# A change to a kernel

A Trainium2 kernel in raw Bass. Each change is traced through the code before it is run; then its result is given, and at the end why.

## The inputs

From the reference program:

~~~python
D_MODEL = 1024
BATCH = 1
SEQ = 256
DEPTH = 1
CHUNK = 64
N_ATTN_HEADS = 8
HEAD_DIM = 64
ATTN_WIDTH = N_ATTN_HEADS * HEAD_DIM
CONV_GROUPS = 8
CONV_WIDTH_CH = 512
CONV_K = 3
Q_BLOCK = 128
FFN_HIDDEN = int(math.ceil(8 * D_MODEL / 3 / 256) * 256)
RMS_EPS = 1e-6
_COLS = [ATTN_WIDTH, ATTN_WIDTH, ATTN_WIDTH, N_ATTN_HEADS,
         CONV_WIDTH_CH, CONV_WIDTH_CH, CONV_WIDTH_CH,
         D_MODEL, D_MODEL]
IN_COLS = sum(_COLS)
_SPLITS = list(np.cumsum(_COLS)[:-1])
MEM_LEN = 256
RET_HEADS = 4
RET_HEAD_DIM = 128
RET_WIDTH = RET_HEADS * RET_HEAD_DIM
DIFF_HEADS = 4
DIFF_HALF_DIM = 64
DIFF_V_DIM = 2 * DIFF_HALF_DIM
DIFF_WIDTH = DIFF_HEADS * DIFF_V_DIM
MIX_WIDTH = RET_WIDTH + DIFF_WIDTH
IN_COLS_2 = 4 * RET_WIDTH + 3 * DIFF_WIDTH
MEM_HEADS = 4
MEM_HEAD_DIM = D_MODEL // MEM_HEADS
D_FF = 2816
CHUNK_2 = 128
EPS = 1e-6
NEG_BIG = -1e30
_drawn_inputs = setup_inputs
def setup_inputs(seed=0):
    out = dict(first_inputs(seed))
    for name, value in second_inputs(seed + 1).items():
        if name != "x":
            out[name + "_2"] = value
    return out
def setup_inputs(seed=0):
    import zlib
    import numpy as np
    out = dict(_drawn_inputs(seed))
    spreads = {}
    factors = {'norm_ffn1_2': 8.0,
     'norm_mix_2': 4.164,
     'ret_norm_2': 8.0,
     'diff_q_norm_2': 8.0,
     'diff_k_norm_2': 8.0,
     'diff_norm_2': 64.0,
     'norm_mem_q_2': 8.0,
     'norm_mem_kv_2': 8.0,
     'mem_q_norm_2': 8.0,
     'mem_k_norm_2': 8.0,
     'norm_ffn2_2': 26.08,
     'norm_out_2': 8.384}
    for name, (base, spread) in spreads.items():
        noise = np.random.default_rng([zlib.crc32(name.encode()), seed]).standard_normal(out[name].shape)
        drawn = base * np.exp(spread * noise) if base else spread * noise
        out[name] = __import__('jax').numpy.asarray(drawn.astype(out[name].dtype))
    for name, factor in factors.items():
        out[name] = (out[name] * factor).astype(out[name].dtype)
    return out
~~~

## The kernel

This version passes the check below. Parts that the changes do not touch are left out, as marked.

~~~python
from contextlib import ExitStack
import concourse.bass as bass
from concourse import mybir
F32 = mybir.dt.float32
F32R = mybir.dt.float32r
ALU = mybir.AluOpType
ACT = mybir.ActivationFunctionType
AX = mybir.AxisListType.X
P = 128
T = 256
D = 1024
KD = D // P
HID = 2816
PAIRS = HID // (2 * P)
CH = 2048
RING = 3
EPS = 1e-6
LAM_INIT = 0.2
Q, K, V, GB, GC, HC, GATE_C, GATE_A = 0, 2, 4, 6, 8, 10, 12, 16
BR0, BR1, OUT1, MEMK = 20, 22, 24, 28
FFN = [32, 67, 128]
# ... lines 22 to 30 left out
def through_banks(chunks, first=0):
# ... lines 32 to 47 left out
ROWS = [N_X0, N_FFN0, N_FFN1, N_MIX2, N_FFN2]
# ... lines 49 to 53 left out
G_FFN1, G_MIX2, G_MEMQ, G_MEMKV, G_FFN2 = 32, 40, 48, 56, 64
CONV, RETN, DIFN, MQN, MKN, DQN, DKN, LAMQ, LAMK, BF = 80, 92, 93, 94, 96, 98, 99, 100, 101, 102
C_ID, C_ONE, C_HALVES, C_TRI, C_CAUSAL, C_END = 0, 128, 256, 384, 640, 896
def build(nc, a, out):
    with ExitStack() as ctx:
        def sb(name, shape, dt=F32):
            return ctx.enter_context(nc.sbuf_tensor(name, shape, dt))
        def sem(name):
            return ctx.enter_context(nc.semaphore(name))
# ... lines 63 to 67 left out
        act_hi, act_lo = act_both[:, :, 0, :], act_both[:, :, 1, :]
        mix_hi = sb("mix_hi", [P, KD, T], F32R)
# ... lines 70 to 76 left out
        rs = sb("rs", [P, T])
        diag = sb("diag", [P, 2, P])
# ... lines 79 to 83 left out
        k_T = sb("k_T", [P, 4, T])
# ... lines 85 to 91 left out
        par = sb("par", [P, P])
# ... lines 93 to 99 left out
        small = sb("small", [P, 160])
        eps_t = sb("eps_t", [P, 1])
        idle = L0[:, 0, :]
# ... lines 103 to 139 left out
        ones = const[:, C_ONE:C_ONE + P]
# ... lines 141 to 143 left out
        eps = eps_t[:, :]
        raw_k = L1[:, :, :].rearrange("p a b -> p (a b)").rearrange("p (t n) -> p t n", t=2)
        square_sums = [norms[:, 4 * n:4 * n + 4] for n in range(10)]
        mean_sq, deviations, factors = ([norms[:, at + 2 * n:at + 2 * n + 2] for n in range(10)] for at in (40, 60, 80))
        q_eps, q_f = small[:, 58:60], small[:, 60:68]
# ... lines 149 to 155 stand in the diff
        nmax, psum_, prec = small[:, 8:24], small[:, 24:40], small[:, 40:56]
        lam, lam_e, lam_p = small[:, 1:2], small[:, 2:4], small[:, 4:6]
        up_banks, gate_banks = (ctx.enter_context(nc.psum_tensor(n, [P, 2, 512], F32)) for n in ("up_banks", "gate_banks"))
        bank = [x[:, i, :] for x in (up_banks, gate_banks) for i in range(2)]
        bank += [ctx.enter_context(nc.psum_tensor(f"bank{i}", [P, 512], F32))[:, :] for i in range(4, 8)]
        pair = [b.rearrange("p (a t) -> p a t", a=2) for b in bank]
        quad = [b.rearrange("p (a t) -> p a t", a=4) for b in bank]
        UP, SUM, AUX, ACC = 0, 2, 3, 4
        gate_halves, up_halves = (x[:, :, :].rearrange("p m (s t) -> p m t s", s=2) for x in (gate_banks, up_banks))
        SCORES, TURN, VALUES = (ACC, ACC + 1, UP, UP + 1), (ACC + 2, SUM, SUM, UP), (ACC + 3, AUX, AUX, UP + 1)
        TURN_Q = (SUM, AUX, ACC, ACC + 1)
        DIFF_OUT, RET_OUT = (ACC + 3, SUM), (SUM, AUX)
# ... lines 168 to 171 left out
        wf_landed, mem_landed, table_landed = sem("wf_landed"), sem("mem_landed"), sem("table_landed")
        landed = [sem(f"landed{i}") for i in range(RING)]
# ... lines 174 to 182 left out
        kscaled_done, k_turned, k_done = sem("kscaled_done"), sem("k_turned"), sem("k_done")
        zeroed, par_turned, par_ready = sem("zeroed"), sem("par_turned"), sem("par_ready")
        x_turned, x_done = sem("x_turned"), sem("x_done")
        act_hi_done, act_lo_done = sem("act_hi_done"), sem("act_lo_done")
# ... lines 187 to 192 stand in the diff
        rn_done, rt_done, rhi_done, rlo_done = sem("rn_done"), sem("rt_done"), sem("rhi_done"), sem("rlo_done")
        wf_hi_done, wf_lo_done = sem("wf_hi_done"), sem("wf_lo_done")
        fz_done, fexp_done, fln_done = sem("fz_done"), sem("fexp_done"), sem("fln_done")
        logf_done, negc_done = sem("logf_done"), sem("negc_done")
        lg_done, lg_free, max_done, exp_done = sem("lg_done"), sem("lg_free"), sem("max_done"), sem("exp_done")
# ... lines 198 to 207 left out
        lam_done, lamx_done = sem("lam_done"), sem("lamx_done")
# ... lines 209 to 215 left out
        w_in, w_in2 = a["w_in"][0], a["w_in_2"][0]
        def wait_read(engine, c):
            engine.wait_ge(up_free_act if c in BY_ACT else up_free, FREED[c])
        def token_result(engine, c, t):
            if t == 0:
                engine.wait_ge(tokens_done, TOKEN_PAIRS.index(c) + 1)
            else:
                engine.wait_ge(used, c + 2)
            return bank[UP + BANK[c + t]]
        def quarter(engine, n, q):
            if q < 3:
                engine.wait_ge(acc_done, 3 * n + q + 1)
            else:
                engine.wait_ge(used, LAST[n])
            return bank[ACC + q]
# ... lines 231 to 237 stand in the diff
                            (G_MEMQ, "norm_mem_q_2"), (G_MEMKV, "norm_mem_kv_2"), (G_FFN2, "norm_ffn2_2")):
                rows(r, KD, a[name][0].rearrange("(k p) -> k p", p=P))
            rows(CONV, 12, a["conv_w"][0].rearrange("j (b p) -> (j b) p", p=P))
            rows(RETN, 1, a["ret_norm_2"])
            rows(DIFN, 1, a["diff_norm_2"])
# ... lines 243 to 252 left out
        def store(engine, t, j):
            cols = slice(512 * j, 512 * j + 512)
            engine.dma_start(out[0, P * t:P * t + P, cols], m_n[:, t, cols]).then_inc(stored, 16)
        @block.sync
        def _(sp):
            def slot(c):
                return c % RING
            def free(c):
                if isinstance(c, int) and c < RING:
                    return
                sp.wait_ge(lo_done, c - RING + 1)
# ... lines 264 to 273 left out
            def wholes(c, w, col, n):
                for i in range(n):
                    whole(c + i, w, col + 256 * i, slot(c + i))
            def norm_rows(name):
                sp.dma_start(gain_rows[:, :], a[name][0:1, :].to_broadcast([P, D])).then_inc(rows_landed, 16)
# ... lines 279 to 281 left out
            def feed_forward(base, w_g, g_col, w_u, u_col, w_d):
                whole(base, w_g, g_col, slot(base))
                whole(base + 1, w_u, u_col, slot(base + 1))
                with sp.Fori(0, PAIRS - 2) as t:
                    c = base + 2 + t * 3
                    whole(c, w_g, t * 256 + (g_col + 256), slot(base + 2))
                    rows(c + 1, w_d, t * 256, 2, 0, D, slot(base + 3))
                    whole(c + 2, w_u, t * 256 + (u_col + 256), slot(base + 4))
                last = base + FFN_CHUNKS - 1
# ... lines 291 to 294 left out
            for half, done in enumerate((half_landed, landed[0])):
                cols = slice(512 * half, 512 * half + 512)
                for t in range(2):
                    sp.dma_start(x_n[:, t, cols], a["x"][0, t * P:t * P + P, cols]).then_inc(x_landed[half], 16)
                sp.dma_start(stage[:, 0, half * CH // 2:(half + 1) * CH // 2].rearrange("p (k n) -> p k n", k=KD // 2),
                             w_in.rearrange("(k p) n -> p k n", p=P)[:, half * KD // 2:(half + 1) * KD // 2, 0:2 * P]
                             ).then_inc(done, 16)
            wholes(Q + 1, w_in, 256, 1)
# ... lines 303 to 310 stand in the diff
                             ).then_inc(table_landed, 16)
            wholes(GB, w_in, 1544, 14)
            for i in range(4):
# ... lines 314 to 346 left out
        def _(pe):
# ... lines 348 to 359 left out
            def up_product(dst, place, hi, lo, ready=None, base=0, halves=False, between=None):
# ... lines 361 to 369 left out
                else:
                    for k in range(KD):
                        if between is not None and k == 2:
                            between()
                        pe.wait_ge(ready, base + k + 1)
# ... lines 375 to 380 left out
            def up(c, hi, lo, ready=None, base=0, between=None):
                up_bank(c)
                up_product(pair[UP + BANK[c]], c % RING, hi, lo, ready, base, between=between)
            def up_tok(c, hi, lo, half, ready=None, base=0, after_group=None):
# ... lines 385 to 388 left out
                for t in range(2):
# ... lines 390 to 394 left out
                    for k in range(4):
                        kk = 4 * half + k
                        if ready is not None and t == 0:
                            pe.wait_ge(ready, base + kk + 1)
# ... lines 399 to 406 left out
            def factor_rows(i, to):
                pe.wait_ge(diag_done, i + 1)
                for t in range(2):
                    mm = pe.matmul(bank[to][:, t * P:t * P + P], ones, diag[:, t, :], start=True, stop=True)
                mm.then_inc(rows_done, 1)
# ... lines 412 to 422 left out
            def logits(g, first, bias):
                qt, b = g // 4, g % 4
                nk = P * (qt + 1)
                if qt:
                    pe.wait_ge(lg_free, first + g - 2)
# ... lines 428 to 456 left out
            def ffn_chunk(c, f, i, first, place):
                pe.wait_ge(ffn_lo_done, i + (f * PAIRS + 1))
                pe.wait_ge(lo_done, c + 1)
                hid_hi, hid_lo = (last_hi, last_lo) if first == "last" else (ffn_hi, ffn_lo)
                wh = w_hi[:, place, :].rearrange("p (k n) -> p k n", k=2)
                wl = w_lo[:, place, :].rearrange("p (k n) -> p k n", k=2)
                down_product(wh, wl, hid_hi, hid_lo, first == "first", acc_done if first == "last" else None,
                             k_done if f == 0 and first == "first" else None)
            def halves_product(banks, place, ready=None, base=0, between=None):
                wh = w_hi[:, place, :].rearrange("p (k n) -> p k n", k=KD)
                wl = w_lo[:, place, :].rearrange("p (k n) -> p k n", k=KD)
                def high(m, k):
                    return pe.matmul(banks[:, m, :], wh[:, k, m * P:m * P + P],
                                     act_both[:, k, :, :].rearrange("p s t -> p (s t)"),
                                     start=k == 0, stop=False, skip_group_check=True)
                def low(m, k):
                    return pe.matmul(banks[:, m, T:2 * T], wl[:, k, m * P:m * P + P], act_both[:, k, 0, :],
# ... lines 474 to 481 stand in the diff
                            mm = low(m, k)
                else:
                    for k in range(KD):
                        if between is not None and k == 2:
                            between()
                        pe.wait_ge(ready, base + k + 1)
                        for m in range(2):
                            high(m, k)
                        for m in range(2):
                            mm = low(m, k)
                mm.then_inc(used, 1)
            def feed_forward(f, prep, norm, banks_before, extra=None, between=None):
                base, n = FFN[f], f * PAIRS
# ... lines 495 to 504 stand in the diff
                    pe.wait_ge(lo_done, c + 1)
                    pe.wait_ge(gate_read, t + (n + 1))
                    halves_product(gate_banks, s[0])
                    if first:
                        pe.wait_ge(rs_done, ROWS.index(norm) + 1)
                    if first and extra is not None:
                        extra()
                    ffn_chunk(c + 1, f, t, first, s[1])
                    pe.wait_ge(lo_done, c + 3)
                    pe.wait_ge(up_read, t + (n + 1))
                    halves_product(up_banks, s[2])
                body(0, "first")
                with pe.Fori(1, PAIRS - 2) as t:
                    body(t, "")
                last = base + FFN_CHUNKS - 1
# ... lines 520 to 524 left out
                halves_product(up_banks, (last - 2) % RING)
                ffn_chunk(last - 1, f, PAIRS - 2, "", (last - 1) % RING)
                ffn_chunk(last, f, PAIRS - 1, "last", last % RING)
                pe.wait_ge(gate_read, n + PAIRS)
            pe.wait_ge(idle_ready, 1)
            for _ in range(10):
                pe.matmul(bank[AUX][:, 0:P], idle, idle, start=True, stop=True)
            pe.wait_ge(ident_landed, 16)
            pe.wait_ge(gain_landed, 16)
            pe.transpose(bank[SUM][:, 0:KD], first_rows[:, :], ident[0:KD, 0:KD]).then_inc(gain_turned, 1)
            for half in range(2):
                pe.wait_ge(x_landed[half], 32)
                for b in (2 * half, 2 * half + 1):
                    for m in range(2):
                        for t in range(2):
# ... lines 540 to 546 stand in the diff
                factor_rows(0, SUM)
            pe.wait_ge(half_lo_done, 1)
# ... lines 549 to 561 stand in the diff
                mm = three(bank[AUX][:, 0:T], wf_hi[:, k, :], wf_lo[:, k, :], act_hi[:, k, :], act_lo[:, k, :],
# ... lines 563 to 568 stand in the diff
            aux(A_LOGF)
            for t in range(2):
                mm = pe.transpose(bank[AUX][:, t * P:t * P + P], logf[:, t * P:t * P + P], ident)
            mm.then_inc(aux_done, 1)
            up(GC, act_hi, act_lo)
            aux(A_CUM)
            pe.matmul(bank[AUX][:, 0:8], tri[:, 0:P], logf_tok[:, 0, 0:8], start=True, stop=True)
            pe.matmul(bank[AUX][:, 8:16], tri[:, P:T], logf_tok[:, 0, 0:8], start=True, stop=False)
            pe.matmul(bank[AUX][:, 8:16], tri[:, 0:P], logf_tok[:, 1, 0:8], start=False, stop=True)
            pe.matmul(bank[AUX][:, T:2 * T], logf_tok[:, 0, :], tri, start=True, stop=False)
            pe.matmul(bank[AUX][:, T + P:2 * T], logf_tok[:, 1, :], tri[:, 0:P],
                      start=False, stop=True).then_inc(aux_done, 1)
            up(GC + 1, act_hi, act_lo)
            up(HC, act_hi, act_lo)
# ... lines 583 to 752 left out
            def out2(j):
                s = slice((4 + 2 * j) % KD, (4 + 2 * j) % KD + 2)
                down(OUT2 + j, mix_hi[:, s, :], mix_lo[:, s, :], j == 0, acc_done if j == 3 else None,
                     between=turn_first if j == 3 else None)
# ... lines 757 to 804 left out
            def mem_output(h):
                pe.wait_ge(mixlo_done, 8 + 2 * h + 2)
                s = slice(2 * h, 2 * h + 2)
                down(OUTM + h, mix_hi[:, s, :], mix_lo[:, s, :], h == 0, acc_done if h == 3 else None,
                     between=(lambda: turn_x(S_FFN2, 0)) if h == 3 else None)
# ... lines 810 to 833 left out
        def _(act):
            copy, table_exp = ACT.Copy, ACT.Exp
            def hi(c):
                place = c % RING
                act.wait_ge(landed[place], 16 * (c // RING + 1))
                if c >= RING:
                    act.wait_ge(used, c - RING + 1)
                act.activation(w_hi[:, place, :], stage[:, place, :], copy).then_inc(hi_done, 1)
            def hi_in_loop(t, first):
                place = first % RING
                act.wait_ge(landed[place], t * 16 + 16 * (first // RING + 1))
                act.wait_ge(used, t * 3 + (first - RING + 1))
                act.activation(w_hi[:, place, :], stage[:, place, :], copy).then_inc(hi_done, 1)
            def gained(gains, col, turned, after, blocks=range(KD)):
                for b in blocks:
                    act.wait_ge(x_turned, 4 * turned + b // 2 + 1)
                    if b == 0 and after:
                        act.wait_ge(used, after)
                    act.activation(act_hi[:, b, :], pair[ACC + b // 2][:, b % 2, :], copy,
                                   scale=gains[:, col + b:col + b + 1]).then_inc(act_hi_done, 1)
            def warm(function):
                act.activation(small[:, 6:7], eps, function)
# ... lines 856 to 867 left out
            def deviation(n):
                act.wait_ge(ms_done, n + 1)
                act.activation(deviations[n], mean_sq[n], ACT.Sqrt, bias=eps, scale=1.0 / D).then_inc(std_done, 1)
            def rows_out(n, of):
                act.wait_ge(rows_done, ROWS.index(n) + 1)
                act.activation(rs[:, :], bank[of][:, 0:T], copy).then_inc(rs_done, 1)
# ... lines 874 to 876 left out
            def scaled_tok(c, t, to, r):
                act.activation(to, token_result(act, c, t), copy, scale=r[:, t:t + 1]).then_inc(up_free_act, 1)
            def exps(tile, L, nk, halves=False):
# ... lines 880 to 886 left out
                e.then_inc(exp_done, 1)
            def feed_forward(f):
                base = FFN[f]
# ... lines 890 to 892 left out
                def hidden_hi(t, i, after, to):
# ... lines 894 to 896 left out
                    act.activation(to, h_T, copy).then_inc(ffn_hi_done, 1)
                hidden(0, 0)
                hidden_hi(0, 0, None if f == 0 else FFN[f - 1] + FFN_CHUNKS, ffn_hi[:, :, :])
                with act.Fori(0, PAIRS - 2) as t:
                    hi_in_loop(t, base + 4)
                    hidden(t, 1)
                    hi_in_loop(t, base + 5)
                    hi_in_loop(t, base + 6)
                    hidden_hi(t, 1, t * 3 + (base + 4), ffn_hi[:, :, :])
                last = base + FFN_CHUNKS - 1
# ... lines 907 to 910 left out
                if last + 1 < CHUNKS:
                    hi(last + 1)
                    hi(last + 2)
# ... lines 914 to 920 stand in the diff
            act.wait_ge(half_landed, 16)
            act.activation(w_hi[:, 0, first], stage[:, 0, first], copy).then_inc(half_hi_done, 1)
# ... lines 923 to 930 stand in the diff
            deviation(N_X0)
            hi(2)
# ... lines 933 to 945 stand in the diff
            act.activation(fe, fe, table_exp).then_inc(fexp_done, 1)
            act.wait_ge(fexp_done, 1)
# ... lines 948 to 953 stand in the diff
            hi(10)
            hi(11)
            act.wait_ge(aux_done, A_CUM + 1)
            act.activation(negc, bank[AUX][:, T:2 * T], copy, scale=-1.0).then_inc(negc_done, 1)
# ... lines 958 to 963 left out
            def conv_hi(b):
# ... lines 965 to 967 left out
                act.activation(mix_hi[:, b, :], y_T[:, b % 2, :], copy).then_inc(mixhi_done, 1)
            def keep_probs(e, to):
                act.wait_ge(tp_done, e + 1)
                act.activation(to, quad[ACC + (e if e < 6 else e - 6) % 4], copy).then_inc(tp_free, 1)
# ... lines 972 to 991 left out
            for b in range(4):
                act.wait_ge(pv_done, b + 1)
                act.activation(mix_hi[:, 4 + b, :], pair[ACC + b][:, 0, :], copy).then_inc(mixhi_done, 1)
# ... lines 995 to 1003 left out
            for i in range(4):
# ... lines 1005 to 1007 left out
                act.activation(act_hi[:, 2 * i:2 * i + 2, :], gate_c[:, 2 * i:2 * i + 2, :], copy).then_inc(act_hi_done, 2)
            hi(26)
            def key_read(p, t):
# ... lines 1011 to 1017 left out
                act.activation(raw_k[:, t, 512 * p:512 * p + 512], src, copy).then_inc(up_free_act, 1)
            for b in range(KD):
# ... lines 1020 to 1022 left out
                act.activation(mix_hi[:, b, :], pair[b // 2][:, b % 2, :], copy,
                               scale=par[:, G_MEMKV + b:G_MEMKV + b + 1]).then_inc(mem_hi_done, 1)
# ... lines 1025 to 1080 left out
            def diff_query(j):
                src = result(DQ + j)
                act.activation(q_sq[j][:, :, :], src, ACT.Square).then_inc(dqsq_done, 1)
                act.activation(q_T[:, 2 * j:2 * j + 2, :], src, copy, scale=par[:, DQN:DQN + 1]).then_inc(up_free_act, 1)
            def diff_key_in(t):
                src = token_result(act, DK, t)
                act.activation(k_sq[t], src, ACT.Square).then_inc(ksq_done, 1)
                act.activation(k_n[t], src, copy).then_inc(up_free_act, 1)
            def diff_key_deviation(t):
# ... lines 1090 to 1092 left out
                act.activation(s, s, ACT.Sqrt, bias=diffk_eps[:, t:t + 1], scale=1.0 / 64).then_inc(kd_done, 1)
            def diff_keys(t):
                act.wait_ge(aux_done, A_DK[t] + 1)
                act.activation(k_T[:, :, t * P:t * P + P], quad[AUX], copy, scale=par[:, DKN:DKN + 1]).then_inc(aux_free, 1)
# ... lines 1097 to 1126 left out
            warm(ACT.Sqrt)
            def head_sums(bank_, t, to, place, done, function, shift=None):
                for h in range(4):
                    i = slice(4 * t + h, 4 * t + h + 1)
                    bias = 0.0 if shift is None else shift[:, i]
                    e = act.activation(place[:, h, :], quad[bank_][:, h, :], function, bias=bias, accum_out=to[:, i])
                e.then_inc(done, 1)
            def head_deviations(t, to, summed, done):
                act.wait_ge(summed, t + 1)
                s = to[:, 4 * t:4 * t + 4]
                act.activation(s, s, ACT.Sqrt, bias=eps, scale=1.0 / P).then_inc(done, 1)
            squares_of_diff = [q[:, :, :].rearrange("p a b -> p (a b)").rearrange("p (h e) -> p h e", h=4) for q in q_sq]
            for t in range(2):
# ... lines 1140 to 1146 stand in the diff
                if t == 0:
                    act.wait_ge(used, MEMV[1] + 2)
                act.activation(mix_hi[:, 4:8, t * P:t * P + P], quad[AUX], copy, scale=par[:, DIFN:DIFN + 1]).then_inc(dhi_done, 1)
            diff_hi(0)
# ... lines 1151 to 1160 left out
            warm(ACT.Sqrt)
# ... lines 1162 to 1173 left out
            for t in range(2):
                act.wait_ge(y_done, 4 + t + 1)
                act.activation(mix_hi[:, 0:4, t * P:t * P + P], rg_s[:, :, t * P:t * P + P], copy).then_inc(rhi_done, 1)
# ... lines 1177 to 1183 left out
            def query_in(p, t):
# ... lines 1185 to 1191 left out
                act.activation(raw_q[:, t, 512 * p:512 * p + 512], src, copy).then_inc(up_free_act, 1)
# ... lines 1193 to 1199 left out
            def mem_exps(h):
# ... lines 1201 to 1205 left out
                e.then_inc(exp_done, 1)
            def mem_out(h):
                act.wait_ge(tp_done, 9 + h + 1)
                act.activation(p_memT[:, h % 2, :, :], pair[TURN[h]], copy).then_inc(tp_free, 1)
            def mem_hi(h):
# ... lines 1211 to 1213 left out
                act.activation(mix_hi[:, 2 * h:2 * h + 2, :], pair[VALUES[h]], copy).then_inc(mixhi_done, 2)
# ... lines 1215 to 1256 left out
            for j in range(2):
                y = m_n[:, 0, 512 * j:512 * j + 512]
                act.activation(y, y, copy, scale=factors[N_OUT][:, 0:1]).then_inc(nat_done[0], 1)
# ... lines 1260 to 1262 left out
        def _(dve):
            steps = [0]
            def then(ins):
                steps[0] += 1
                ins.then_inc(dve_step, 1)
                dve.wait_ge(dve_step, steps[0])
            def over(r, n=2, p=slice(0, P)):
                return r[p, None, :].to_broadcast([p.stop - p.start, n, T])
            def lo(c):
                place = c % RING
                dve.wait_ge(hi_done, c + 1)
                dve.tensor_tensor(w_lo[:, place, :], stage[:, place, :], w_hi[:, place, :].bitcast(F32),
                                  ALU.subtract).then_inc(lo_done, 1)
            def lo_in_loop(t, first):
                place = first % RING
                dve.wait_ge(hi_done, t * 3 + (first + 1))
                dve.tensor_tensor(w_lo[:, place, :], stage[:, place, :], w_hi[:, place, :].bitcast(F32),
                                  ALU.subtract).then_inc(lo_done, 1)
            def gained(gains, col, prep, blocks=range(KD)):
                for b in blocks:
                    dve.wait_ge(act_hi_done, 8 * prep + b // 2 * 2 + 2)
                    dve.scalar_tensor_tensor(act_lo[:, b, :], pair[ACC + b // 2][:, b % 2, :], gains[:, col + b:col + b + 1],
                                             act_hi[:, b, :].bitcast(F32), ALU.mult, ALU.subtract
                                             ).then_inc(act_lo_done, 1)
            def mean_square(n):
                dve.wait_ge(ssq_done, 4 * n + 4)
                dve.tensor_tensor(mean_sq[n], square_sums[n][:, 0:2], square_sums[n][:, 2:4], ALU.add).then_inc(ms_done, 1)
            def inverse(n):
                dve.wait_ge(std_done, n + 1)
                dve.reciprocal(factors[n], deviations[n]).then_inc(r_done, 1)
# ... lines 1293 to 1300 left out
            def residual(s, q, scale=None):
                src, x = quarter(dve, s, q), of_x(x_n, q)
                if scale is None:
                    dve.tensor_tensor(x, src, x, ALU.add).then_inc(x_done, 1)
                else:
                    dve.scalar_tensor_tensor(x, src, scale, x, ALU.mult, ALU.add).then_inc(x_done, 1)
            def after_norm(n, s, rows):
# ... lines 1308 to 1315 left out
                for q in range(4):
                    x, t = of_x(x_n, q), q % 2
                    dve.scalar_tensor_tensor(x, of_x(m_n, q), factors[n][:, t:t + 1], x, ALU.mult, ALU.add).then_inc(x_done, 1)
# ... lines 1319 to 1321 left out
            def scaled(c, to, r):
                dve.tensor_tensor(to, result(c), over(r), ALU.mult).then_inc(up_free, 1)
            def softmax_max(tile, L, nk):
                o = 8 * (tile % 2)
                dve.wait_ge(dve_step, steps[0])
                dve.tensor_reduce(nmax[:, o:o + 8], L[:, :, 0:nk], AX, ALU.max, negate=True).then_inc(max_done, 1)
            def inverse_sums(tile):
                o = 8 * (tile % 2)
                dve.wait_ge(exp_done, tile + 1)
                then(dve.reciprocal(prec[:, o:o + 8], psum_[:, o:o + 8]))
                return o
            def read_scores(g, first):
                qt, b = g // 4, g % 4
                nk = P * (qt + 1)
                L = L1 if qt else L0
                dve.wait_ge(lg_done, first + g + 1)
                for i in range(2):
                    m = 2 * b + i
                    src = pair[ACC + b - b % 2 + i][:, b % 2, 0:nk]
                    if first == 0:
                        ins = dve.scalar_tensor_tensor(L[:, m, :], src, c_tok[:, qt, m:m + 1],
                                                       causal[:, T - nk:T], ALU.add, ALU.add)
                    else:
                        ins = dve.scalar_tensor_tensor(L[:, m, :], src, diff_f[:, 8 * qt + m:8 * qt + m + 1],
                                                       alibi[:, b, T - nk:T], ALU.mult, ALU.add)
                ins.then_inc(lg_free, 1)
                dve.wait_ge(lg_free, first + g + 1)
            def gate_sum(done):
                dve.wait_ge(used, done)
                dve.tensor_reduce(g_s, gate_halves, AX, ALU.add).then_inc(gate_read, 1)
            def feed_forward(f, extra=None):
                base = FFN[f]
                def gate_part(t, i):
# ... lines 1355 to 1360 left out
                    dve.tensor_tensor(g_s, g_s, over(rs), ALU.mult).then_inc(gate_scaled, 1)
                def silu_part(t, i):
                    dve.wait_ge(silu_done, t + (f * PAIRS + i + 1))
                    dve.tensor_tensor(silu, silu, over(rs), ALU.mult).then_inc(silu_scaled, 1)
                def up_part(t, i, chunk, to=ffn_lo[:, :, :], of=ffn_hi[:, :, :]):
                    n = f * PAIRS + i + 1
                    dve.wait_ge(used, t * 3 + (chunk + 1))
                    dve.tensor_reduce(u_s, up_halves, AX, ALU.add).then_inc(up_read, 1)
# ... lines 1369 to 1372 left out
                    dve.tensor_tensor(to, h_T, of.bitcast(F32), ALU.subtract).then_inc(ffn_lo_done, 1)
# ... lines 1374 to 1394 left out
            dve.memset(idle, 0.0).then_inc(idle_ready, 1)
            dve.wait_ge(gain_turned, 1)
            dve.tensor_copy(first_gain[:, :], bank[SUM][:, 0:KD]).then_inc(gain_done, 1)
# ... lines 1398 to 1403 left out
            gained(first_gain, 0, 0, range(4, KD))
            half_lo(slice(CH // 2, CH), hi_done, lo_done)
# ... lines 1406 to 1412 left out
            def query(c):
                src, b = result(c), 2 * (c - Q)
                dve.scalar_tensor_tensor(q_T[:, b:b + 2, :], src, 0.125, over(rs), ALU.mult, ALU.mult).then_inc(up_free, 1)
            query(Q)
            dve.wait_ge(zeroed, 6)
            lo(3)
# ... lines 1419 to 1434 stand in the diff
            dve.wait_ge(aux_free, A_F + 1)
            then(dve.tensor_scalar(fz, fz, par[:, BF:BF + 1], None, ALU.add))
# ... lines 1437 to 1451 stand in the diff
            scaled(GC, z_T[:, 0:2, 2:T + 2], rs)
            lo(11)
            dve.wait_ge(aux_done, A_CUM + 1)
            dve.wait_ge(negc_done, 1)
            dve.tensor_copy(c_tok[:, :, :].rearrange("p a b -> p (a b)"), bank[AUX][:, 0:16])
            for r in (slice(32, 64), slice(96, P)):
                ins = dve.scalar_tensor_tensor(negc[r], bank[AUX][r, T:2 * T], -1.0, negc[r].bitcast(F32),
                                               ALU.mult, ALU.subtract)
            ins.then_inc(aux_free, 1)
            dve.wait_ge(aux_free, A_CUM + 1)
            scaled(GC + 1, z_T[:, 2:4, 2:T + 2], rs)
            lo(12)
            scaled(HC, hc_T[:, 0, :, :], rs)
# ... lines 1465 to 1516 left out
            for b in range(4):
                dve.wait_ge(mixhi_done, 4 + b + 1)
                dve.tensor_tensor(mix_lo[:, 4 + b, :], pair[ACC + b][:, 0, :], mix_hi[:, 4 + b, :].bitcast(F32),
                                  ALU.subtract).then_inc(mixlo_done, 1)
# ... lines 1521 to 1523 left out
            for j in range(2):
                dve.wait_ge(used, BR0 + j + 1)
                dve.wait_ge(gates_done, 2 * j + 2)
                for i in range(2):
                    g = gate_c[:, 4 * j + 2 * i:4 * j + 2 * i + 2, :]
                    ins = dve.tensor_tensor(g, pair[ACC + 2 * j + i], g, ALU.mult)
                ins.then_inc(br_free, 1)
                lo(23 + j)
            for j in range(2):
                dve.wait_ge(gates_done, 4 + 2 * j + 2)
                for i in range(2):
# ... lines 1535 to 1540 left out
                    dve.tensor_tensor(g, pair[ACC + 2 * j + i], g, ALU.mult).then_inc(br_free, 1)
                    dve.wait_ge(br_free, 3 + 2 * j + i)
                    dve.tensor_tensor(gate_c[:, s, :], gate_c[:, s, :], g, ALU.add).then_inc(merged, 1)
# ... lines 1544 to 1550 left out
            for b in range(KD):
                dve.wait_ge(mem_hi_done, b // 2 * 2 + 2)
                dve.scalar_tensor_tensor(mix_lo[:, b, :], pair[b // 2][:, b % 2, :], par[:, G_MEMKV + b:G_MEMKV + b + 1],
                                         mix_hi[:, b, :].bitcast(F32), ALU.mult, ALU.subtract).then_inc(mem_lo_done, 1)
# ... lines 1555 to 1558 left out
            dve.scalar_tensor_tensor(k_eps, deviations[N_MEM], EPS, deviations[N_MEM], ALU.mult, ALU.mult).then_inc(keps_done, 1)
# ... lines 1560 to 1570 left out
            dve.reciprocal(k_f, k_f).then_inc(kf_done, 1)
# ... lines 1572 to 1604 left out
            dve.scalar_tensor_tensor(diff_eps, std, 64 * EPS, std, ALU.mult, ALU.mult).then_inc(teps_done, 1)
# ... lines 1606 to 1609 left out
            def diff_key_sums(t):
                dve.wait_ge(ksq_done, t + 1)
                dve.tensor_reduce(diffk_f[:, 8 * t:8 * t + 8], groups(k_sq[t]), AX, ALU.add).then_inc(ksum_done, 1)
# ... lines 1613 to 1625 left out
            dve.reciprocal(diff_f, diff_f).then_inc(diff_f_done, 1)
# ... lines 1627 to 1635 left out
            scaled(RQ, rq_T[:, 0:2, :], rs)
            for g in range(4, 6):
                read_scores(g, 8)
            dve.tensor_reduce(nmax[:, 8:12], L1[:, 0:4, :], AX, ALU.max, negate=True).then_inc(max_half, 1)
            for g in range(6, 8):
# ... lines 1641 to 1663 stand in the diff
                then(dve.reciprocal(f, f))
                dve.tensor_tensor(diff_n[:, t, :].rearrange("p (h e) -> p h e", h=4), quad[DIFF_OUT[t]],
                                  f[:, :, None].to_broadcast([P, 4, P]), ALU.mult).then_inc(dn_done, 1)
            lo(114)
            def diff_lo(t):
                dve.wait_ge(dhi_done, t + 1)
                s = slice(t * P, t * P + P)
                dve.scalar_tensor_tensor(mix_lo[:, 4:8, s], quad[AUX], par[:, DIFN:DIFN + 1], mix_hi[:, 4:8, s].bitcast(F32),
                                         ALU.mult, ALU.subtract).then_inc(dlo_done, 1)
            diff_lo(0)
            dve.wait_ge(sc_done, 1)
            for b in range(2):
                dve.tensor_tensor(a_T0[:, 2 * b:2 * b + 2, :], pair[ACC + b], decay[:, 2 * b:2 * b + 2, :], ALU.mult)
            dve.tensor_tensor(a_T1, quad[ACC + 2], decay[:, :, 0:P], ALU.mult).then_inc(at_done, 1)
# ... lines 1678 to 1698 left out
            for t in range(2):
                dve.wait_ge(rt_done, t + 1)
                g = rg_s[:, :, t * P:t * P + P]
                dve.scalar_tensor_tensor(g, quad[UP + t], par[:, RETN:RETN + 1], g, ALU.mult, ALU.mult).then_inc(y_done, 1)
            for t in range(2):
                dve.wait_ge(rhi_done, t + 1)
                s = slice(t * P, t * P + P)
                dve.tensor_tensor(mix_lo[:, 0:4, s], rg_s[:, :, s], mix_hi[:, 0:4, s].bitcast(F32), ALU.subtract).then_inc(rlo_done, 1)
# ... lines 1707 to 1719 left out
            def query_factor(b):
                dve.wait_ge(qdev_done, b + 1)
                dve.reciprocal(q_f[:, 4 * b:4 * b + 4], q_f[:, 4 * b:4 * b + 4]).then_inc(qf_done, 1)
# ... lines 1723 to 1734 left out
            def mem_normal(h):
                dve.wait_ge(exp_done, 4 + h + 1)
# ... lines 1737 to 1768 left out
            mem_lo(3)
            lo(128)
            for q in range(3):
# ... lines 1772 to 1779 stand in the diff
            lo(130)
            gate_sum(FFN[2] + 1)
            lo(131)
# ... lines 1783 to 1796 left out
        def _(pool):
            steps = [0]
            def then(ins):
# ... lines 1800 to 1811 stand in the diff
                pool.tensor_tensor(zs, zs, hc_T[:, j, :, :], ALU.mult).then_inc(z_done, 1)
            pool.wait_ge(kf_done, 1)
            for h in range(4):
# ... lines 1815 to 1819 left out
def constants():
# ... lines 1821 to 1823 left out
    tri = np.concatenate([i[:, None] <= i[None, :], np.ones((P, P))], 1)
# ... lines 1825 to 1848 left out
~~~

## The check

Each version is built for the chip and then run in the instruction-level simulator with its race detector on. The run must end, and the outputs must be finite and agree with the reference within bounds. A version can fail by a data race, a semaphore race, a deadlock, NaN or inf, wrong values, a read of memory that it has not written, or a refusal by the build. The simulator fills memory that was never written with NaN and refuses most reads of bytes that still belong to an earlier tile.

## Change 1, to the kernel above

~~~diff
--- before.py
+++ after.py
@@ -149,7 +149,7 @@
         k_eps, k_f = small[:, 68:70], small[:, 72:80]
         diff_eps, diffk_eps = small[:, 80:82], small[:, 82:84]
         diff_f, diffk_f = small[:, 84:100], small[:, 100:116]
-        do_f = small[:, 116:124]
+        do_f, do_eps = small[:, 116:124], small[:, 140:148]
         ro_mean, ro_f = small[:, 124:132], small[:, 132:140]
         q_sq = [h_sq, h_std]
         scratch = [sq_out[:, :], *(x[:, :, :].rearrange("p a b -> p (a b)") for x in (h_sq, h_std))]
@@ -187,6 +187,7 @@
         aux_done, aux_free = sem("aux_done"), sem("aux_free")
         teps_done, dqsq_done, diff_f_done = sem("teps_done"), sem("dqsq_done"), sem("diff_f_done")
         ksq_done, ksum_done, kd_done, kn_done = sem("ksq_done"), sem("ksum_done"), sem("kd_done"), sem("kn_done")
+        dmean_done = sem("dmean_done")
         dsum_done, dd_done, dn_done = sem("dsum_done"), sem("dd_done"), sem("dn_done")
         dt_done, dhi_done, dlo_done = sem("dt_done"), sem("dhi_done"), sem("dlo_done")
         rsum_done, rmean_done, rsq_done, rd_done = sem("rsum_done"), sem("rmean_done"), sem("rsq_done"), sem("rd_done")
@@ -231,7 +232,7 @@
         def of_x(x, q):
             return x[:, q % 2, 512 * (q // 2):512 * (q // 2) + 512]
         def parameters(engine):
-            engine.wait_ge(zeroed, 1)
+            engine.wait_ge(zeroed, 3)
             def rows(r, n, src, cols=P, at=0):
                 engine.dma_start(par_rows[r:r + n, at:at + cols], src).then_inc(par_landed, 16)
             for r, name in ((G_MIX_PRE, "norm_mix_pre"), (G_FFN_PRE, "norm_ffn_pre"), (G_FFN1, "norm_ffn1_2"), (G_MIX2, "norm_mix_2"),
@@ -303,8 +304,8 @@
             sp.dma_start(const[:, P:C_END], a["consts"][:, P:C_END]).then_inc(const_landed, 16)
             wholes(K, w_in, 256 * 2, 1)
             sp.dma_start(wf[:, :, :], w_in.rearrange("(k p) n -> p k n", p=P)[:, :, 1536:1544]).then_inc(wf_landed, 16)
+            wholes(K + 1, w_in, 256 * 3, 1)
             parameters(sp)
-            wholes(K + 1, w_in, 256 * 3, 1)
             token_pair(V, w_in, 1024)
             for r in range(0, P, 32):
                 sp.dma_start(sel[r:r + 32, :, :], a["consts"][0:32, C_END:C_END + 1024].rearrange("p (h m) -> p h m", h=8)
@@ -474,8 +475,6 @@
                                      start=False, stop=k == KD - 1, skip_group_check=True)
                 if ready is None:
                     for m in range(2):
-                        if between is not None and m:
-                            between()
                         for k in range(KD):
                             high(m, k)
                         for k in range(KD):
@@ -495,10 +494,11 @@
                 pe.wait_ge(lo_done, base + 1)
                 aux(A_BEFORE_FFN[f])
                 halves_product(gate_banks, base % RING, act_lo_done, 8 * prep, between)
+                factor_rows(ROWS.index(norm), ACC)
                 pe.wait_ge(lo_done, base + 2)
                 for c in banks_before:
                     wait_read(pe, c)
-                halves_product(up_banks, (base + 1) % RING, between=lambda: factor_rows(ROWS.index(norm), ACC))
+                halves_product(up_banks, (base + 1) % RING)
                 s = [(base + 2 + j) % RING for j in range(3)]
                 def body(t, first):
                     c = base + 2 + t * 3
@@ -540,7 +540,7 @@
                             d0 = (2 * b + m) * P
                             mm = pe.transpose(pair[ACC + b][:, m, t * P:t * P + P], x_n[:, t, d0:d0 + P], ident)
                     mm.then_inc(x_turned, 1)
-                for _ in range(6 + 8 * half):
+                for _ in range(0 if half else 12):
                     pe.matmul(bank[AUX][:, 0:P], idle, idle, start=True, stop=True)
             def first_factors():
                 pe.wait_ge(const_landed, 16)
@@ -549,13 +549,11 @@
             up_product(pair[UP], 0, act_hi, act_lo, act_lo_done, 0, halves=True)
             pe.wait_ge(gain_done, 1)
             up(Q + 1, act_hi, act_lo, between=first_factors)
+            up(K, act_hi, act_lo)
+            up(K + 1, act_hi, act_lo)
             pe.wait_ge(par_landed, 16 * 24)
             pe.wait_ge(rs_done, 1)
             pe.transpose(bank[SUM][:, 0:P], par_rows[:, :], ident).then_inc(par_turned, 1)
-            up(K, act_hi, act_lo)
-            up(K + 1, act_hi, act_lo)
-            pe.wait_ge(par_ready, 2)
-            pe.matmul(bank[SUM][:, 0:2], ones, lam_p, start=True, stop=True).then_inc(lam_done, 1)
             pe.wait_ge(wf_lo_done, 1)
             aux(A_F)
             for k in range(KD):
@@ -563,6 +561,8 @@
                            k == 0, k == KD - 1)
             mm.then_inc(aux_done, 1)
             tokens(V, act_hi, act_lo)
+            pe.wait_ge(par_ready, 2)
+            pe.matmul(bank[SUM][:, 0:2], ones, lam_p, start=True, stop=True).then_inc(lam_done, 1)
             up(GB, act_hi, act_lo)
             up(GB + 1, act_hi, act_lo)
             pe.wait_ge(logf_done, 1)
@@ -914,7 +914,8 @@
             act.dma_start(ident, a["consts"][:, C_ID:C_ID + P]).then_inc(ident_landed, 16)
             act.dma_start(first_rows[:, :], a["norm_mix_pre"][0].rearrange("(k p) -> k p", p=P)).then_inc(gain_landed, 16)
             act.wait_ge(idle_ready, 1)
-            act.activation(diag[:, 0, 0:1], idle[:, 0:1], copy)
+            act.wait_ge(zeroed, 2)
+            warm(ACT.Sqrt)
             first, second = slice(0, CH // 2), slice(CH // 2, CH)
             act.wait_ge(gain_done, 1)
             gained(first_gain, 0, 0, 0, range(0, 4))
@@ -923,8 +924,6 @@
             gained(first_gain, 0, 0, 0, range(4, KD))
             act.wait_ge(landed[0], 16)
             act.activation(w_hi[:, 0, second], stage[:, 0, second], copy).then_inc(hi_done, 1)
-            act.wait_ge(zeroed, 6)
-            warm(ACT.Sqrt)
             hi(1)
             for q in range(4):
                 square(N_X0, q, of_x(x_n, q))
@@ -933,13 +932,12 @@
             rows_out(N_X0, SUM)
             hi(3)
             act.wait_ge(wf_landed, 16)
+            act.wait_ge(zeroed, 6)
             act.activation(wf_hi4, wf4, copy).then_inc(wf_hi_done, 1)
             hi(4)
             hi(5)
             hi(6)
             hi(7)
-            act.wait_ge(lam_done, 1)
-            act.activation(lam_e, bank[SUM][:, 0:2], table_exp).then_inc(lamx_done, 1)
             act.wait_ge(r_done, N_X0 + 1)
             scaled_tok(V, 0, v_tok[:, 0, :], factors[N_X0])
             act.wait_ge(fz_done, 1)
@@ -948,6 +946,8 @@
             act.activation(fe, fe, ACT.Ln, bias=1.0).then_inc(fln_done, 1)
             hi(8)
             scaled_tok(V, 1, v_tok[:, 1, :], factors[N_X0])
+            act.wait_ge(lam_done, 1)
+            act.activation(lam_e, bank[SUM][:, 0:2], table_exp).then_inc(lamx_done, 1)
             act.wait_ge(table_landed, 64)
             act.activation(sel_r, sel, copy)
             hi(9)
@@ -1140,7 +1140,9 @@
                 act.wait_ge(pv_done, 4 + t + 1)
                 head_sums(DIFF_OUT[t], t, do_f, squares_of_diff[t], dsum_done, ACT.Square)
             for t in range(2):
-                head_deviations(t, do_f, dsum_done, dd_done)
+                act.wait_ge(dmean_done, t + 1)
+                s = do_f[:, 4 * t:4 * t + 4]
+                act.activation(s, s, ACT.Sqrt).then_inc(dd_done, 1)
             hi(114)
             def diff_hi(t):
                 act.wait_ge(dt_done, t + 1)
@@ -1419,16 +1421,16 @@
             query(Q + 1)
             dve.wait_ge(wf_hi_done, 1)
             dve.tensor_tensor(wf_lo4, wf4, wf_hi4.bitcast(F32), ALU.subtract).then_inc(wf_lo_done, 1)
+            lo(4)
+            scaled(K, k_T[:, 0:2, :], rs)
+            lo(5)
+            scaled(K + 1, k_T[:, 2:4, :], rs)
             dve.wait_ge(par_turned, 1)
             dve.tensor_copy(par[:, :], bank[SUM][:, 0:P]).then_inc(par_ready, 1)
             dve.wait_ge(par_ready, 1)
             dve.tensor_tensor(lam_p[0:64, 0:1], par[0:64, LAMQ:LAMQ + 1], par[0:64, LAMK:LAMK + 1], ALU.mult)
             dve.tensor_tensor(lam_p[64:P, 1:2], par[64:P, LAMQ:LAMQ + 1], par[64:P, LAMK:LAMK + 1], ALU.mult
                               ).then_inc(par_ready, 1)
-            lo(4)
-            scaled(K, k_T[:, 0:2, :], rs)
-            lo(5)
-            scaled(K + 1, k_T[:, 2:4, :], rs)
             lo(6)
             dve.wait_ge(aux_done, A_F + 1)
             dve.tensor_tensor(fz, bank[AUX][:, 0:T], rs[:, :], ALU.mult).then_inc(aux_free, 1)
@@ -1437,15 +1439,15 @@
             dve.scalar_tensor_tensor(fe, fz, -1.0, fz, ALU.mult, ALU.min).then_inc(fz_done, 1)
             lo(7)
             lo(8)
-            dve.wait_ge(lamx_done, 1)
-            then(dve.tensor_tensor(lam, lam_e[:, 1:2], lam_e[:, 0:1], ALU.subtract))
-            then(dve.tensor_scalar(lam, lam, -LAM_INIT, None, ALU.add))
-            then(dve.tensor_scalar(par[:, DIFN:DIFN + 1], par[:, DIFN:DIFN + 1], 1.0 - LAM_INIT, None, ALU.mult))
             dve.wait_ge(fln_done, 1)
             dve.scalar_tensor_tensor(logf, fz, 0.0, fe, ALU.min, ALU.subtract).then_inc(logf_done, 1)
             scaled(GB, gb_T[:, 0:2, :], rs)
             lo(9)
             scaled(GB + 1, gb_T[:, 2:4, :], rs)
+            dve.wait_ge(lamx_done, 1)
+            then(dve.tensor_tensor(lam, lam_e[:, 1:2], lam_e[:, 0:1], ALU.subtract))
+            then(dve.tensor_scalar(lam, lam, -LAM_INIT, None, ALU.add))
+            then(dve.tensor_scalar(par[:, DIFN:DIFN + 1], par[:, DIFN:DIFN + 1], 1.0 - LAM_INIT, None, ALU.mult))
             lo(10)
             dve.wait_ge(aux_done, A_LOGF + 1)
             dve.tensor_copy(logf_tok[:, :, :].rearrange("p t q -> p (t q)"), bank[AUX][:, 0:2 * P]).then_inc(aux_free, 1)
@@ -1641,23 +1643,30 @@
                 read_scores(g, 8)
             dve.tensor_reduce(nmax[:, 12:16], L1[:, 4:8, :], AX, ALU.max, negate=True).then_inc(max_done, 1)
             def difference(tile, L, nk):
-                o = inverse_sums(tile)
-                odd = prec[:, o + 1:o + 8:2]
-                dve.tensor_scalar(odd, odd, lam, None, ALU.mult)
-                first = L[:, 0:8:2, 0:nk]
-                then(dve.tensor_tensor(first, first, prec[:, o:o + 8:2, None].to_broadcast([P, 4, nk]), ALU.mult))
+                o = 8 * (tile % 2)
+                dve.wait_ge(exp_done, tile + 1)
+                even, odd = psum_[:, o:o + 8:2], prec[:, o + 1:o + 8:2]
+                then(dve.reciprocal(odd, psum_[:, o + 1:o + 8:2]))
+                then(dve.scalar_tensor_tensor(odd, even, lam, odd, ALU.mult, ALU.mult))
                 for h in range(4):
                     ins = dve.scalar_tensor_tensor(L[:, 2 * h, 0:nk], L[:, 2 * h + 1, 0:nk], prec[:, o + 2 * h + 1:o + 2 * h + 2],
                                                    L[:, 2 * h, 0:nk], ALU.mult, ALU.add)
                 ins.then_inc(p_done, 1)
             difference(2, L0, P)
             difference(3, L1, T)
+            for t in range(2):
+                even = psum_[:, 8 * t:8 * t + 8:2]
+                then(dve.scalar_tensor_tensor(do_eps[:, 4 * t:4 * t + 4], even, EPS, even, ALU.mult, ALU.mult))
             lo(111)
             scaled(RQ + 1, rq_T[:, 2:4, :], rs)
             lo(112)
             scaled(RK, rk_T[:, 0:2, :], rs)
             lo(113)
             scaled(RK + 1, rk_T[:, 2:4, :], rs)
+            for t in range(2):
+                dve.wait_ge(dsum_done, t + 1)
+                s = slice(4 * t, 4 * t + 4)
+                dve.scalar_tensor_tensor(do_f[:, s], do_f[:, s], 1.0 / P, do_eps[:, s], ALU.mult, ALU.add).then_inc(dmean_done, 1)
             for t in range(2):
                 dve.wait_ge(dd_done, t + 1)
                 f = do_f[:, 4 * t:4 * t + 4]
@@ -1772,8 +1781,9 @@
                 residual(S_FFN2, q)
             gained(par, G_FFN2, 6, range(0, 2))
             residual(S_FFN2, 3)
-            gained(par, G_FFN2, 6, range(2, KD))
+            gained(par, G_FFN2, 6, range(2, 4))
             lo(129)
+            gained(par, G_FFN2, 6, range(4, KD))
             mean_square(N_FFN2)
             inverse(N_FFN2)
             spread(N_FFN2)
@@ -1800,12 +1810,12 @@
                 steps[0] += 1
                 ins.then_inc(pool_step, 1)
                 pool.wait_ge(pool_step, steps[0])
+            pool.memset(small[:, :], 0.0).then_inc(zeroed, 1)
+            pool.memset(eps_t[:, :], EPS).then_inc(zeroed, 1)
             pool.memset(par_rows[:, :], 0.0).then_inc(zeroed, 1)
-            pool.memset(small[:, :], 0.0).then_inc(zeroed, 1)
             pool.memset(wf_hi.bitcast(F32), 0.0).then_inc(zeroed, 1)
             pool.memset(wf_lo.bitcast(F32), 0.0).then_inc(zeroed, 1)
             pool.memset(z_T[:, :, 0:2], 0.0).then_inc(zeroed, 1)
-            pool.memset(eps_t[:, :], EPS).then_inc(zeroed, 1)
             for j in range(2):
                 wait_read(pool, HC + j)
                 zs = z_T[:, 2 * j:2 * j + 2, 2:T + 2]
~~~

### Trace

1. The hunks in order.
- `do_eps = small[:, 140:148]` is new.
- `dmean_done` is a new semaphore.
- `parameters` waits `zeroed` 3, not 1.
- SP issues chunk K+1 (3, slot 0) before `parameters`.
- `halves_product` loses `between` in its `ready is None` arm. `feed_forward` calls `factor_rows(..., ACC)` after the gate product.
- The idle matmuls into AUX become 12 and 0.
- PE turns `par_rows` through SUM after K+1. The lambda matmul into SUM comes after `tokens(V)`.
- ACT warms Sqrt after `zeroed` 2 and drops the `diag` write. `zeroed` 6 is waited before `wf_hi4`. The lambda exp moves behind `scaled_tok(V, 1)`.
- ACT takes `Sqrt` of `do_f` after `dmean_done`.
- DVE moves the `par` copy behind K+1 and the lambda arithmetic behind GB+1. `difference` leaves the even heads unnormalised. `do_eps` and the mean step are new.
- `lo(129)` comes before blocks 4 and later of the last `gained`.
- Pool memset order becomes small, eps_t, par_rows, wf_hi, wf_lo, z_T.

2. `zeroed`. All six increments shown are Pool memsets. Value 1 means `small`, 2 means `eps_t`, 3 means `par_rows`. `warm` writes `small[:, 6:7]` and reads `eps`, and it waits 2. `parameters` writes `par_rows` and waits 3. `wf_hi4` is written after 6, and the `wf_lo4` write on DVE also follows `dve.wait_ge(zeroed, 6)`. `deviation(N_X0)` reads `eps`, covered by ACT's earlier wait for 2. Is the lambda input ordered? `lam_p` is written by DVE after its wait for 6, and its other halves hold memset zeros. All match the new order.

3. The removed `diag[:, 0, 0:1]` write. Does anything need it? It stored a zero from `idle` in place of a warm-up. PE reads `diag` only after `diag_done`, which is not this instruction's increment. The lines of `spread` are left out, but that write gave no signal of its own, so no semaphore count depended on it.

4. The start of the chunk pipeline. SP chunk 3 waits `lo_done` 1, which the second `half_lo` supplies. `parameters` then waits only for Pool. Chunks 4 and 5 wait `lo_done` 2 and 3. PE waits `par_landed` 384 after K+1 and before V. Could DVE starve K+1? K+1 needs `lo(3)` and the read of Q+1, and both precede the new position of `wait_ge(par_turned, 1)`. `lo(4)` needs `hi(4)` (`used` 2), and `lo(5)` needs `hi(5)` (`used` 3, K done). `scaled(K + 1)` needs `used` 4. PE reaches all of these before the par transpose. No cycle.

5. From there to GB. The PE sequence is par transpose, A_F in AUX, V (4, 5), lambda, GB (6), GB+1 (7). ACT `hi(7)` waits `used` 5, chunk 4 done; PE needs `lo(4)` for it. DVE then copies `par`, does `lo(6)` and waits `A_F + 1`, given before V. It makes `fz`, and `lo(7)` follows `hi(7)`. ACT computes Exp and Ln and then `hi(8)` (`used` 6). `tokens(V)` needs only `lo(5)` and bank reads of K and K+1, both done. `hi(8)` then feeds `lo(8)`. PE waits `par_ready` 2, which DVE gave before `lo(6)`. The lambda matmul raises `lam_done`, and ACT, past `scaled_tok(V, 1)`, runs the exp. GB needs `lo(6)`. `hi(9)` needs `used` 7. DVE takes GB, `lo(9)`, GB+1 and then waits `lamx_done`, which ACT gave before `hi(9)`. `hi(10)` needs `used` 8, GB+1. The chain moves.

6. Bank SUM. After the gain transpose, the writers here are `factor_rows(0, SUM)`, the par transpose and lambda. The first is read by `rows_out`, and PE waits `rs_done` 1 before the transpose. The transpose is read by DVE before `par_ready` 1, and PE waits 2. Lambda is read by ACT before `hi(9)`. Could V or GB use SUM? `through_banks` is left out. In the old order DVE's par copy overlapped K and K+1, and ACT's lambda read overlapped V, with no wait between. GB's bank is not printed, but ACT's read lies close behind V. Later writers of SUM visible in the names belong to the differential, retention and memory stages. No collision is shown.

7. `par` and `lam` readers. `par[:, BF]` is read by DVE after its wait on `par_ready` 1. `lam` is read first in `difference(2, ...)`, and the DIFN column by ACT in `diff_hi`, both far behind GB+1. The `then` calls wait for completion of each step, which answers the stale-scalar warning the Trainium skill gives for Vector instructions.

8. `factor_rows` before the up product. Does PE overwrite bank ACC under a reader? The gate product waits `act_lo_done` per k up to `8 * prep + 8`. Each `act_lo` block reads ACC after the matching `act_hi` read, so all readers have finished. Does `rs` change under its readers? Old order put `wait_read` for `banks_before` ahead of it. The readers shown, `scaled` and `query` among them, are on DVE, and `diag_done` comes from the later spread on that same engine (for FFN2 the printed `spread(N_FFN2)`). The first `ffn_chunk` writes ACC only after `rs_done`. Deadlock: for f = 2, `spread` stands after `lo(129)` and all `gained`, and PE has given everything they need; `lo(130)` is not needed for it. The removed `between` arm had only this caller in the printed lines.

9. `lo(129)` between blocks. It waits `hi_done` 130. `hi(129)` waits `used` 127 and its landing (`lo_done` 127), available before the gate product. PE's gate product finishes only after act_lo blocks 4 to 7, now behind `lo(129)`, so could ACT reach `hi(129)` only after the gate product? ACT's order here is left out. `hi(129)` itself names no such wait. ACT's norm deviation waits for `ms_done`, which came after `lo(129)` before too. `x_turned` relies on residuals already given and at most on the turn at k == 2, which needs act_lo blocks 0 and 1. Nothing printed closes a cycle.

10. The arithmetic of `difference`. Let s1 and s2 be the even and odd sums. `odd` becomes 1/s2, then s1·lam/s2. The result is E1 + E2·s1·lam/s2 = s1 · (E1/s1 + lam·E2/s2). That is the old matrix scaled by s1 per token and head. The norm of the output needs mean(o²) + EPS·s1². `do_eps` is `even * EPS * even`, and `do_f / P + do_eps` is formed before Sqrt with no bias. Exact. Indices: tile 2 has o = 0 for t = 0, and tile 3 has o = 8 for t = 1; `8 * t : 8 * t + 8 : 2` gives four heads, matching `4 * t`. Partitions are tokens in both. The sums are at most 256 after max subtraction, so nothing overflows. Operand legality: SBUF fp32, a `[P, 1]` scalar and two tensors of shape [P, 4].

11. Order around `do_f`. ACT accumulates and raises `dsum_done`. DVE waits t + 1, rewrites and raises `dmean_done`; ACT waits t + 1, takes the root and raises `dd_done`; DVE then inverts. ACT emits both `dsum` groups before the first `dmean` wait, so no circle arises. `do_eps` was completed by `then`. `psum_` is reused only by later exps. `prec` even columns are now unwritten here, but `difference` reads only odd ones. Columns 140 to 148 lie inside 160 and touch no printed slice of `small`; uses in left-out lines cannot be seen.

12. Idle matmuls: 12 and none, both behind `idle_ready`, with no result read. Harmless.

13. Weighing. No fault is found. The riskiest new access is ACC written by the earlier `factor_rows`; it is closed by `act_lo_done` up to `8 * prep + 8`. The second is the unnormalised attention, closed by `do_eps` carrying s1². Remaining doubt lies in left-out lines: the place of `hi(129)` and other columns of `small`. The forecast is a pass.

Verdict before the run: it passes the check (chance of passing: 81 in 100).

### Result

The version passed the check. It also gave the right result on a Trainium2 chip.

## Why change 1 passed

A near version failed with a data race:

~~~text
RaceCondition: Single-core race (core 0)
WRITE(mix_hi) without proper synchronization with prior op WRITE(mix_hi) which is Pool instruction #8, but this WRITE is only synchronized with Pool instructions through #6.
Prior Instruction I-6451 :  PL Memset out=[dt.float32@mix_hi_set:[[2048, 128], [1, 1024]]] mode=Const constant=0  update:S[zeroed]++1
Current Instruction I-4527 : ACT Activation wait:S[wf_landed]>=16 out=[dt.float32r@mix_hi_set:[[2048, 128], [32, 32], [1, 8]]] in=[dt.float32@wf_set:[[64, 128], [8, 8], [0, 4], [1, 8]], 0, 1, 0] func=ActivationFunctionType.Copy  update:S[wf_hi_done]++1
~~~

From that version to this one (the hunks that bear on the fault; 6 others are left out):

~~~diff
--- before.py
+++ after.py
@@ -932,4 +933,5 @@
             hi(3)
             act.wait_ge(wf_landed, 16)
+            act.wait_ge(zeroed, 6)
             act.activation(wf_hi4, wf4, copy).then_inc(wf_hi_done, 1)
             hi(4)
~~~

The change moves ACT's early `warm(ACT.Sqrt)` ahead and lowers its wait from `zeroed` 6 to 2. Pool now clears `small` and `eps_t` first, so 2 is enough for the warm-up and for `deviation(N_X0)`. It is not enough for the write of `wf_hi4`: `pool.memset(wf_hi.bitcast(F32), 0.0)` is the fourth memset, and the ACT copy fills part of the bytes that it clears.

The added `act.wait_ge(zeroed, 6)` just before `act.activation(wf_hi4, wf4, copy)` keeps those writes in order. DVE keeps its own `dve.wait_ge(zeroed, 6)` before the `wf_lo4` write.

The near version lacks exactly that ACT wait. Its message names the pair: Pool memset I-6451, which is Pool instruction #8, and ACT activation I-4527, which updates `wf_hi_done` and is ordered with Pool only through #6. The distance of two matches a wait that reached the second memset but not the fourth. The rule, from the message, is that a write to bytes another engine wrote must be synchronized with that prior write; `wf_landed` orders the DMA load of `wf`, not the memset. In the kernel before the change, the wait for 6 ahead of `warm(ACT.Sqrt)` gave this protection.

The new attention scaling also holds by the code: `do_eps` carries `EPS` times the squared even sum.

The trace in hindsight. Step 2 decided it: it counted the six increments, separated what 2, 3 and 6 protect, and stated that "`wf_hi4` is written after 6". The near version's run shows the race when that wait is missing. Step 13 ranked the early ACC write as riskiest instead; step 8 closes that one through `act_lo_done`, but the near run points at `zeroed`. Steps 10 and 11 recount correctly: the even sum scales each head and `do_eps` restores the epsilon term. Step 6 left the banks of V and GB to unprinted lines and leaned on ACT's read lying "close behind V", which is no ordering. Step 9 left the place of `hi(129)` open, and step 11 the unseen uses of `small`. The pass settles these for this version in the simulator, and the chip run gave the right result.

To carry over. When a wait is lowered or moved so that an early instruction can start sooner, list every later read or write that relied on the old value, and recount the reordered increments for each, initial memsets of shared bytes included.
